# A change to a kernel

A Trainium2 kernel in raw Bass. Each change is traced through the code before it is run; then its result is given, and at the end why.

## The inputs

From the reference program:

~~~python
D_MODEL = 1024
BATCH = 1
SEQ = 128
DEPTH = 2
DEC_BATCH = 1
DEC_SEQ = 256
PAST_LEN = 128
GRID_W = 64
N_EVEN = (DEPTH + 1) // 2
N_ODD = DEPTH // 2
RMS_EPS = 1e-6
NEG_INF = -1e30
SSD_INNER = D_MODEL
SSD_HEADDIM = 64
SSD_HEADS = SSD_INNER // SSD_HEADDIM
SSD_GROUPS = 2
SSD_STATE = 128
SSD_CONV = 5
SSD_CHUNK = 128
SSD_XBC = SSD_INNER + 2 * SSD_GROUPS * SSD_STATE
HY_CH = D_MODEL
HY_ORDER = 2
HY_SHORT = 3
HY_BANDS = 16
HY_FEAT = 1 + 2 * HY_BANDS
HY_HID = 64
HY_MIN_DECAY = abs(math.log(1e-2) / 1.5)
HY_MAX_DECAY = abs(math.log(1e-2) / 0.3)
EVEN_IN = SSD_INNER + SSD_XBC + SSD_HEADS + 3 * HY_CH
EVEN_OUT = SSD_INNER + HY_CH
HEAD_DIM = 64
NA_HEADS = D_MODEL // 128
NA_WIDTH = NA_HEADS * HEAD_DIM
NA_WIN_R = 8
NA_WIN_C = 16
NA_QCB = 16
NA_KCB = NA_QCB + NA_WIN_C
MLA_HEADS = D_MODEL // 128
MLA_Q_RANK = D_MODEL // 4
MLA_KV_RANK = D_MODEL // 8
MLA_NOPE = 64
MLA_ROPE = 32
MLA_V = 64
MLA_QK = MLA_NOPE + MLA_ROPE
ROPE_FREQS = MLA_ROPE // 4
MOE_GROUPS = 4
~~~

The reference program's inputs, by name, type and shape:

~~~text
x_prompt: float32 [1, 128, 1024]
x_sample: float32 [1, 256, 1024]
state_ssd: float32 [1, 1, 2, 16, 64, 128]
cache_na_k: float32 [1, 1, 8, 128, 64]
cache_na_v: float32 [1, 1, 8, 128, 64]
cache_mla_ckv: float32 [1, 1, 128, 128]
cache_mla_krope: float32 [1, 1, 128, 32]
c: float32 [1, 1024]
c_ctx: float32 [1024]
w_ada: float32 [2, 1024, 6144]
b_ada: float32 [2, 6144]
norm_mix: float32 [2, 1024]
norm_ffn: float32 [2, 1024]
norm_final: float32 [1024]
ev_w_in: float32 [1, 1024, 5648]
ev_conv_w: float32 [1, 5, 1536]
ev_conv_b: float32 [1, 1536]
ssd_A_log: float32 [1, 2, 16]
ssd_dt_bias: float32 [1, 2, 16]
ssd_d: float32 [1, 16]
ssd_norm: float32 [1, 1024]
hy_conv_w: float32 [1, 3, 3072]
hy_conv_b: float32 [1, 3072]
hy_w1: float32 [1, 33, 64]
hy_b1: float32 [1, 64]
hy_w2: float32 [1, 64, 64]
hy_b2: float32 [1, 64]
hy_w3: float32 [1, 64, 4096]
hy_freq: float32 [1, 2, 64]
hy_bias: float32 [1, 2, 1024]
ev_w_out: float32 [1, 2048, 1024]
od_w_in: float32 [1, 1024, 1952]
mla_q_norm: float32 [1, 256]
mla_w_uq: float32 [1, 256, 768]
mla_kv_norm: float32 [1, 128]
mla_w_ukv: float32 [1, 128, 1024]
na_rel_bias: float32 [1, 8, 15, 31]
od_w_out: float32 [1, 1024, 1024]
moe_w_gr: float32 [2, 1024, 4]
moe_b_gr: float32 [2, 4]
moe_w_er: float32 [2, 1024, 32]
moe_b_er: float32 [2, 32]
moe_w_gate: float32 [2, 32, 1024, 256]
moe_w_up: float32 [2, 32, 1024, 256]
moe_w_down: float32 [2, 32, 256, 1024]
~~~

## The kernel

This version passes the check below. Parts that the changes do not touch are left out, as marked.

~~~python
from contextlib import ExitStack
import math
import numpy as np
import concourse.bass as bass
from concourse import mybir
F32 = mybir.dt.float32
I32 = mybir.dt.int32
BF16 = mybir.dt.bfloat16
ALU = mybir.AluOpType
ACT = mybir.ActivationFunctionType
AX_X = mybir.AxisListType.X
P = 128
D = 1024
KD = D // P
LP, LS = 128, 256
T = LP + LS
NT = T // P
# ... lines 18 to 26 left out
AH, AD = 8, 64
GRID_W, WIN_R, WIN_C = 64, 8, 16
ROPE = 32
QK = AD + ROPE
QR = 256
E, PERG, NG, HID = 32, 8, 4, 256
# ... lines 33 to 49 left out
def stream_plan():
# ... lines 51 to 60 left out
    second = [("od", b) for b in (3, 0, 1, 2)] + [("odout", b) for b in range(2)]
    return first, second
FIRST, SECOND = stream_plan()
LOADS = FIRST + SECOND
LOAD_AT = {n: k for k, n in enumerate(LOADS)}
SSD_NEXT = LOAD_AT[("hy", 0, 0)] + NSLOT - 1
SSD_SLOT = SSD_NEXT % NSLOT
HY_PARAMS = [len(FIRST) - 6, len(FIRST) - 7]
HY_SLOTS = [k % NSLOT for k in HY_PARAMS]
HY_LENT = (len(FIRST) - 5) % NSLOT
OUT_BANK = (6, 0, 1, 4, 5, 2, 3, 7)
FILTERS_AFTER = ("hy", 2, 5)
LAST_UTK, LAST_SPEC_S, LAST_INV = ("utk", *HYO[-1], 1), ("inv", *HYO[-1], 0, 0), ("inv", *HYO[-1], 1, 1)
assert len(FIRST) % NSLOT == 3 and len(SECOND) % NSLOT == 0 and 3 * PAIRS % NSLOT == 0
TURNS = [(kind, i, g) for kind in ("na", "ml") for g in range(AH // 2) for i in ("p", 0, 1)]
QUADS = [(t, q) for t in range(NT) for q in range(4)]
# ... lines 77 to 83 stand in the diff
ADA_ENDS = {(0, 3): 0, (0, 11): 4, (1, 11): 0}
def bank_plan():
    j = []
    def job(name, by, block=None, bank=None):
        j.append((name, by, block, bank))
    def ada(l, b):
        for i in range(2):
            job(("adaw", l, b + i), "act" if (l, b + i) in ADA_ENDS else "none", ("ada", l, b + i), ADA_BANK)
        if (l, b + 1) in ADA_ENDS:
            job(("ada", l, b + 1), "dve")
    def ada_after(name):
        l, *bs = ADA_AFTER.get(name, (0,))
        for b in bs:
            ada(l, b)
    def scaled(which, t, early="", own=(None, None)):
        job(("xn", which, t, 0), "act" + early, None, own[0])
        job(("xn", which, t, 1), "dve" + early, None, own[1])
# ... lines 101 to 124 left out
            if t < NT:
                for half in range(2):
                    job(("xtk", t, half), "act")
                job(("btk", t), "act")
            elif t == NT:
                for t in range(NT):
                    job(("wt", t), "act")
    job(("cb", 0), "dve")
    for step in range(-1, len(QUADS)):
        if step + 1 < len(QUADS):
            t, q = QUADS[step + 1]
            job(("E", t, q), "act")
        if step >= 0:
# ... lines 138 to 143 stand in the diff
            for g in range(2):
                job(("st0", i, g), "act") if i < 2 else job(("st", i - 2, g), "dve")
            if i == 0:
                for d in range(2):
                    for g in range(2):
                        job(("sinit", d, g), "act")
        if step in OFF_AFTER:
            for g in range(2):
                job(("off", *OFF_AFTER[step], g), "dve")
    for q in range(3):
        for c in range(KD):
            job(("hy", q, c), "act", ("hy", q, c // 4) if c % 4 == 3 else None, FILL_BANK[c] if (q, c) in ((0, 0), (0, 1)) else None)
            if (q, c) == (0, 1):
# ... lines 157 to 167 left out
        for t, bank in ((0, 6), (2, 7)):
# ... lines 169 to 198 left out
    def by_token(l, t, own):
        for h in range(2):
            job(("htk", l, t, h), "rows", None, own[h])
    def outward(name, which, l):
        def own(*banks):
            return tuple(OUT_BANK[b] for b in banks) if l == 0 else (None, None)
        for t in range(NT):
            for h in range(2):
# ... lines 207 to 210 left out
                if h == 0 and t:
                    scaled(which, t - 1, "", own(*((6, 7), (0, 1))[t - 1]))
                    if t == 2:
                        job(("lg", l, 0), "dve", None, own(2, 2)[0])
        job(("lg", l, 1), "dve", None, own(6, 6)[0])
        by_token(l, 0, own(3, 1))
        scaled(which, 2, "_chunks", own(7, 0))
        by_token(l, 1, own(2, 4))
        job(("lg", l, 2), "dve", None, own(5, 5)[0])
# ... lines 220 to 223 left out
        job(("tbl0", l), "dve", None, 5)
        job(("tbl", l), "dve", None, 6)
        job(("MOE", l), "none")
    def spread(l):
        job(("pick", l), "act", None, 7)
        for v in range(2):
            for h in range(2):
                job(("gff", l, v, h), "weighed", None, (0, 1, 2, 7)[2 * v + h])
        for t in range(NT):
            for h in range(2):
                job(("last", l, t, h), "dve", None, (3, 4, 5, 6, 3, 4)[2 * t + h])
    outward("wout", "ffn0", 0)
# ... lines 236 to 244 stand in the diff
            job(("lat", 3), "act")
        if c == 2:
            job(("ss", "q"), "act")
            job(("ss", "kv"), "act")
    job(("mctx",), "act")
    job(("ckvtok",), "act")
    for r in range(2):
        job(("qr", r), "act")
    for g in range(AH // 2):
        job(("qn", g), "act")
        job(("kn", g), "act")
    for t in range(4):
# ... lines 257 to 262 left out
    for t in range(NT):
        job(("v", t), "act", ("od", 2) if t == 2 else None, (6, 7, 4)[t])
# ... lines 265 to 290 left out
    at, held, banks, prior = 7, {}, [], []
    for i, (_, _, _, bank) in enumerate(PLAN):
# ... lines 293 to 314 left out
C_ID, C_LT, C_ONE, C_GT, C_LE, C_GE = (i * P for i in range(6))
# ... lines 316 to 377 left out
def build_kernel(nc, A, K, outs):
    with ExitStack() as ctx:
        sems = {}
        def S(name):
            if name not in sems:
                sems[name] = ctx.enter_context(nc.semaphore(name))
            return sems[name]
# ... lines 385 to 387 left out
        xR = sb("xR", [P, NT, D])
# ... lines 389 to 399 left out
        ar = sb("arena", [P, 19744])
        psum = ctx.enter_context(nc.psum_tensor("bank", [P, 8, 512], F32))
# ... lines 402 to 406 left out
        after, upto = cst[:, C_GT:C_GT + P], cst[:, C_LE:C_LE + P]
        before, since = cst[:, C_LT:C_LT + P], cst[:, C_GE:C_GE + P]
# ... lines 409 to 424 left out
        xn = {w: area(at, NT, D) for w, at in (("mix0", 8192), ("ffn0", 0), ("mix1", 14336), ("ffn1", 0))}
# ... lines 426 to 531 left out
        ob, xsT, hidT = area(0, D), area(D, D), area(18528, HID)
# ... lines 533 to 538 left out
        yg = [area(6144 + 2048 * t, 2, D) for t in range(NT)]
# ... lines 540 to 544 left out
        rsc_g, rsc_e = rsc[:, 140:152], rsc[:, 152:155]
# ... lines 546 to 551 left out
        ysw = scr[:, 612:618]
        diag0 = cst[:, C_GT:C_GT + NT * P].rearrange("p (t n) -> p t n", t=NT)
        pick_tok = area(18784, NT, P)
        pick_slot = area(19168, NT, P)
# ... lines 556 to 559 left out
        NORMS = ["mix0", "ffn0", "mix1", "ffn1", "final"]
        MOD_AT = {"mix0": (0, 0), "ffn0": (0, 24), "mix1": (1, 0), "ffn1": (1, 24)}
        def cols(t):
            return slice(t * P, (t + 1) * P)
        def wide(h):
            return slice(h * 512, (h + 1) * 512)
# ... lines 566 to 568 left out
        done = S("pe_done")
        taken = {x: S(x + "_took") for x in ("act", "dve", "rows", "turn")}
        def full(eng, *name):
            eng.wait_ge(done, JOB[name] + 1)
        def took(eng, *name):
# ... lines 574 to 576 left out
            if TAKER[i] == "weighed":
                eng.wait_ge(S("weighed"), 2 * NT * name[1] + 4 * name[2] + name[3] + 1)
# ... lines 579 to 589 left out
        def bank(*name):
            return banks[BANK[JOB[name]]]
# ... lines 592 to 600 left out
        def block_source(b):
# ... lines 602 to 612 left out
            if b[0] == "od":
# ... lines 614 to 616 left out
        def block_view(b):
            s = slot(LOAD_AT[b])
            if b == ("od", 3):
# ... lines 620 to 636 left out
        def _(sp):
            for t in range(NT):
                src = A["x_prompt"][0] if t == 0 else A["x_sample"][0, (t - 1) * P:t * P, :]
                sp.dma_start(xR[:, t, :], src).then_inc(S("x_in"), 16)
# ... lines 641 to 725 left out
            def row_loads(l, r):
# ... lines 727 to 730 left out
                for h in range(2):
                    sp.dma_start(yg[0][:, :, wide(h)], src[0][:, :, wide(h)]).then_inc(S("yg0%d" % h), 16)
                for t in range(1, NT):
                    sp.dma_start(yg[t], src[t]).then_inc(S("yg%d" % t), 16)
# ... lines 735 to 758 left out
        def _(pe):
# ... lines 760 to 767 left out
            def mm(out, lhsT, rhs, start, stop_):
                return nc.tensor.matmul(out, lhsT, rhs, start=start, stop=stop_, skip_group_check=True)
# ... lines 770 to 812 left out
            def scaled(which, t):
                for h in range(2):
                    ps = open_bank("xn", which, t, h)
                    pe.wait_ge(S("xn%d" % h), NT * NORMS.index(which) + t + 1)
                    for c in range(4):
                        last = tr(ps[:, cols(c)], xn[which][:, t, cols(4 * h + c)])
                    last.then_inc(done, 1)
# ... lines 820 to 964 left out
            def state_terms(t, d):
                took(pe, "sinit", 1, 1)
                if (t, d) != (1, 0):
                    took(pe, "st", 1, 1)
                for g in range(2):
                    ps = open_bank("off", t, d, g)
                    mm(ps[:, :], xbcT[:, KD + 2 + g, t * P:(t + 1) * P], sent[:, t + 1 if d else t - 1, g * 512:(g + 1) * 512], True, True)\
                        .then_inc(done, 1)
            def outputs(step, t, q):
                ps = open_bank("y", t, q)
                pe.wait_ge(S("mm"), step + 1)
                if t:
                    took(pe, "off", t, 1, 1)
# ... lines 978 to 990 left out
            def hy_ahead(n):
                for c, k in ahead[:n]:
                    if k == 0:
                        took(pe, *PLAN[PRIOR[JOB[("hy", 0, c)]]][0])
                    mm(bank("hy", 0, c)[:, 0:T], block_view(("hy", 0, 0))[:, k, c * P:(c + 1) * P], hT[:, k, :], k == 0, False)
                del ahead[:n]
            chunk_scores(0)
            arrived(("hy", 0, 0))
            for step in range(-1, len(QUADS)):
                if step + 1 < len(QUADS):
                    decays(step + 1, *QUADS[step + 1])
                hy_ahead(1 if step >= 0 else 2)
                if step >= 0:
# ... lines 1004 to 1009 stand in the diff
                if step in OFF_AFTER:
                    state_terms(*OFF_AFTER[step])
            def product(t, h, k):
                act_at = szT[:, k, cols(t)] if k < KD else hyT[:, k - KD, cols(t)]
                return mm(banks[OUT_BANK[2 * t + h]], act_at, block_view(("wout", k // 4))[:, k % 4, wide(h)], k == 0, k == 2 * KD - 1)
            def first_states():
                pe.wait_ge(S("yn"), KD)
                arrived(("wout", 0))
                arrived(("wout", 1))
                for h in range(2):
                    took(pe, *PLAN[PRIOR[JOB[("wout", 0, h)]]][0])
                    for k in range(KD):
                        product(0, h, k)
# ... lines 1023 to 1131 left out
            def after_half(l, t, h):
                if h == 0 and t:
                    scaled("ffn%d" % l, t - 1)
# ... lines 1135 to 1170 left out
            def last_norm(l):
                router(l, 1)
                by_token(l, 0)
                scaled("ffn%d" % l, 2)
# ... lines 1175 to 1197 left out
            def moe(l):
# ... lines 1199 to 1234 left out
                s = {x: S("%s%d" % (x, l)) for x in
                     ("x_ps", "x_act", "x_dve", "g_done", "gu_done", "hid", "ht_done", "ht_act", "down_done", "d_act", "d_dve")}
# ... lines 1237 to 1267 left out
                def down(n, b, place=None):
# ... lines 1269 to 1274 left out
                    if not (isinstance(n, int) and n == 0):
                        pe.wait_ge(s["d_act"], n)
                        pe.wait_ge(s["d_dve"], n)
# ... lines 1278 to 1302 left out
                def gates(v):
                    for h in range(2):
                        ps = open_bank("gff", l, v, h)
                        mm(ps[:, :], ones[0:1, :], gff_row[:, v, wide(h)], True, True).then_inc(done, 1)
# ... lines 1307 to 1312 left out
                last.then_inc(done, 1)
                down(n - 1, 0, 2)
                pe.wait_ge(S("rows_gff_in"), 16 * (2 * l + 1))
                pe.wait_ge(s["x_act"], n + 1)
                pe.wait_ge(s["x_dve"], n + 1)
                gates(0)
                pe.wait_ge(s["hid"], n)
                gate_up(n, 1, lambda: gates(1))
                turn_hidden(n, 1)
                down(n, 1)
                pe.wait_ge(s["hid"], 2 * r)
                pe.wait_ge(s["ht_act"], 2 * r)
                took(pe, "pick", l)
# ... lines 1326 to 1337 stand in the diff
                        ps = open_bank("gfin", h)
                        mm(ps[:, :], ones[0:1, :], gfin_row[:, wide(h)], True, True).then_inc(done, 1)
            moe(0)
            lat_w = block_view(("od", 3))
            def latent(c, t0, t1):
                for k in range(KD):
                    last = mm(bank("lat", c)[:, t0 * P:t1 * P], lat_w[:, k, c * P:(c + 1) * P], hT[:, k, t0 * P:t1 * P], k == 0, k == KD - 1)
                return last
            def first_tile(c):
                took(pe, *PLAN[PRIOR[JOB[("lat", c)]]][0])
                latent(c, 0, 1)
            scaled("mix1", 0)
            scaled("mix1", 1)
            mixer_input("mix1", 0)
            arrived(("od", 3))
            first_tile(0)
            first_tile(1)
            scaled("mix1", 2)
            first_tile(2)
            mixer_input("mix1")
            for c in range(3):
                open_bank("lat", c)
                latent(c, 1, NT).then_inc(done, 1)
            ps = open_bank("kr")
# ... lines 1362 to 1366 left out
            for c in range(8):
                if c % 4 == 0:
                    arrived(("od", c // 4))
                project(("qk", c), block_view(("od", c // 4)), c % 4 * P, hT)
                if c == 0:
                    ps = open_bank("lat", 3)
                    took(pe, "kr")
# ... lines 1374 to 1472 left out
            arrived(("od", 2))
            for t in range(NT):
                ps = open_bank("v", t)
                w = block_view(("od", 2))
# ... lines 1477 to 1494 left out
        def _(act):
# ... lines 1496 to 1512 left out
            def root(which, width):
                full(act, "ss", which)
                A_(rstd, bank("ss", which)[:, 0:T], ACT.Sqrt, bias=eps[:, 0:1], scale=1.0 / width).then_inc(taken["act"], 1)
            squared = [0]
            def squares(t, h):
                A_(unread, xR[:, t, wide(h)], ACT.Square, scale=D ** -0.5, accum_out=nsum[:, t, h:h + 1]).then_inc(S("xsq"), 1)
# ... lines 1519 to 1526 left out
            def scale(which, t):
                act.wait_ge(S("xrs"), NT * NORMS.index(which) + t + 1)
                A_(xn[which][:, t, 0:512], xR[:, t, 0:512], ACT.Copy, scale=nrs[:, t:t + 1]).then_inc(S("xn0"), 1)
            def take_scaled(which, t):
# ... lines 1531 to 1535 left out
                for c in range(4):
                    last = A_(hT[:, c, cols(t)], bank("xn", which, t, 0)[:, cols(c)], ACT.Identity, scale=gmod[:, i, c, v:v + 1],
# ... lines 1538 to 1562 left out
            for t in range(NT):
                for h in range(2):
                    squares(t, h)
                if t:
                    scale("mix0", t - 1)
            scale("mix0", NT - 1)
# ... lines 1569 to 1574 left out
            for g in range(2):
# ... lines 1576 to 1579 left out
                for c, t in FIRST_MOD["act"]:
                    k, v = 4 * g + c, min(t, 1)
                    A_(hT[:, k, cols(t)], bank("xn", "mix0", t, g)[:, cols(c)], ACT.Identity, scale=gmod[:, 0, k, v:v + 1],
# ... lines 1583 to 1599 left out
            A_(dtw[:, 1, :], dtw[:, 1, :], ACT.Exp).then_inc(S("dt_act"), 1)
# ... lines 1601 to 1603 left out
            A_(arow, arow, ACT.Exp).then_inc(S("dt_act"), 1)
            def ramps(n):
                t, q = QUADS[n]
                for d, (dst, m) in enumerate(((rfs[n % 2], upto), (rbs[n % 2], since))):
                    for j in range(4):
                        last = A_(dst[:, j, :], m, ACT.Copy, scale=dta[:, t, d, 4 * q + j:4 * q + j + 1])
# ... lines 1610 to 1612 left out
            for c in range(KD):
# ... lines 1614 to 1625 left out
                elif c == Z_SCAN + NT:
                    for t in range(NT):
                        full(act, "wt", t)
                        if t:
                            A_(eoff[:, t - 1, :], bank("wt", t)[:, 64:96], ACT.Exp)
                        A_(wexp[:, t, :], bank("wt", t)[:, 0:64], ACT.Exp).then_inc(taken["act"], 1)
# ... lines 1632 to 1645 left out
            for n, (t, q) in enumerate(QUADS):
# ... lines 1647 to 1649 left out
                A_(expEs[n % 2].rearrange("p h l -> p (h l)"), bank("E", t, q)[:, :], ACT.Exp).then_inc(taken["act"], 1)
# ... lines 1651 to 1715 left out
            def moe(l):
                which, name = "ffn%d" % l, ("wout", "odout")[l]
                for t in range(NT):
                    for h in range(2):
                        took(act, name, t, h)
                        if t == 0 and h == 0:
                            A_(spare, eps[:, 0:1], ACT.Sqrt)
                        squares(t, h)
                        if h == 0 and t:
                            take_scaled(which, t - 1)
                    scale(which, t)
                take_scaled(which, NT - 1)
                if l == 1:
                    act.wait_ge(S("cache_out"), 64)
                for t in range(NT):
                    for h in range(2):
                        full(act, "htk", l, t, h)
                        A_(htok[:, t, wide(h)], bank("htk", l, t, h)[:, :], ACT.Copy).then_inc(taken["rows"], 1)
# ... lines 1734 to 1743 stand in the diff
                     ("x_ps", "x_act", "x_dve", "gu_done", "silu", "hid", "ht_done", "ht_act", "down_done", "d_act", "d_dve")}
                def take_rows(n, b):
                    act.wait_ge(s["x_ps"], n + 1)
                    A_(xsT[:, 0:512], banks[0][:, :], ACT.Copy).then_inc(s["x_act"], 1)
                def take_gate(n, b):
                    act.wait_ge(s["gu_done"], n + 1)
                    if not (isinstance(n, int) and n < 2):
                        act.wait_ge(s["hid"], n - 1)
                    A_(sg[:, b, :], banks[2 + b][:, 0:HID], ACT.Silu).then_inc(s["silu"], 1)
                def take_hidden(n, b):
                    act.wait_ge(s["ht_done"], n + 1)
                    if not (isinstance(n, int) and n < 1):
                        act.wait_ge(s["down_done"], n)
                    A_(hidT, banks[4][:, 0:HID], ACT.Copy).then_inc(s["ht_act"], 1)
                def take_down(n, b, stored):
                    act.wait_ge(s["down_done"], n + 1)
                    act.wait_ge(S("stored%d_%d" % (l, 1 - b)), stored)
                    A_(ob[:, 0:512], banks[5][:, :], ACT.Copy).then_inc(s["d_act"], 1)
                take_rows(0, 0)
                take_gate(0, 0)
                take_rows(1, 1)
                take_hidden(0, 0)
                with act.Fori(0, r - 1) as i:
                    for b in range(2):
                        n = 2 * i + 1 + b
                        take_gate(n, 1 - b)
                        take_rows(n + 1, b)
# ... lines 1771 to 1788 stand in the diff
                    scale("mix1", 0)
                measure(1)
                if l == 0:
                    scale("mix1", 1)
                    take_scaled("mix1", 0)
                measure(2)
            moe(0)
            scale("mix1", 2)
            take_scaled("mix1", 1)
            take_scaled("mix1", 2)
            for c in range(3):
                full(act, "lat", c)
                A_(latT[:, c, :], bank("lat", c)[:, 0:T], ACT.Copy).then_inc(taken["act"], 1)
            full(act, "kr")
            A_(krsum, bank("kr")[:, 0:T], ACT.Copy).then_inc(taken["act"], 1)
            took(act, "lat", 2)
# ... lines 1805 to 1807 left out
            for c in range(8):
# ... lines 1809 to 1811 left out
                if c == 0:
                    full(act, "lat", 3)
                    A_(krT[:, 0:T], bank("lat", 3)[:, 0:T], ACT.Copy).then_inc(taken["act"], 1)
                if c == 2:
                    root("q", QR)
                    full(act, "ss", "kv")
                    A_(rkv, bank("ss", "kv")[:, 0:T], ACT.Sqrt, bias=eps[:, 0:1], scale=1.0 / P).then_inc(taken["act"], 1)
# ... lines 1819 to 1844 left out
            def exps(n):
                kind, i, g = TURNS[n]
                b, w = n % 3, (1 if i == "p" else 3) * P
                scale = (AD if kind == "na" else QK) ** -0.5
# ... lines 1849 to 1851 left out
                for a in range(2):
                    A_(prob[b][:, a, 0:w], bank("score", n, a)[:, 0:w], ACT.Exp, bias=nrows[:, b, 1, a:a + 1], scale=scale,
# ... lines 1854 to 1880 left out
            for t in range(NT):
                dst = outs[0][0] if t == 0 else outs[1][0, (t - 1) * P:t * P, :]
                for h in range(2):
                    act.wait_ge(S("fin%d" % t), h + 1)
                    act.dma_start(dst[:, wide(h)], xR[:, t, wide(h)]).then_inc(S("y_out"), 16)
# ... lines 1886 to 1888 left out
        def _(dve):
            TT, TS, STT = nc.vector.tensor_tensor, nc.vector.tensor_scalar, nc.vector.scalar_tensor_tensor
            COPY, RED = nc.vector.tensor_copy, nc.vector.tensor_reduce
            link = Chain(dve, "dve_chain")
            mult, add, sub = ALU.mult, ALU.add, ALU.subtract
            def col(name, i):
                return par[:, PAR[name] + i:PAR[name] + i + 1]
            def take(ins):
                ins.then_inc(taken["dve"], 1)
# ... lines 1898 to 1901 left out
            def ada(l, b0):
                if (l, b0 + 1) in ADA_ENDS:
# ... lines 1904 to 1908 left out
                    take(TT(mod[:, l, 4 * first:4 * (first + n), :].rearrange("p (b m) v -> p b m v", m=4), sums,
# ... lines 1910 to 1914 left out
            def gain(i, l, name, chunk0, last_block):
                took(dve, "ada", l, last_block)
                g = par[:, PAR[name] + l * KD:PAR[name] + (l + 1) * KD]
                STT(out=gmod[:, i, :, :], in0=mod[:, l, chunk0:chunk0 + KD, :], scalar=1.0, in1=over(g, 2),
                    op0=add, op1=mult).then_inc(S("gain"), 1)
                dve.wait_ge(S("gain"), i)
            def root(which, t):
# ... lines 1922 to 1925 left out
                if which != "final":
                    TS(xn[which][:, t, 512:D], xR[:, t, 512:D], nrs[:, t:t + 1], None, mult).then_inc(S("xn1"), 1)
# ... lines 1928 to 1939 left out
            def add_gated(name, l, t, h):
# ... lines 1941 to 1944 left out
                link(TT(ps[:, :], ps[:, :], grows[min(t, 1)][:, wide(h)], mult))
                take(TT(xR[:, t, wide(h)], xR[:, t, wide(h)], ps[:, :], add))
# ... lines 1947 to 1955 left out
            def first_mod(g):
# ... lines 1957 to 1960 left out
                take(TT(mod[:, 0, 0:16, :].rearrange("p (j g m) v -> p g j m v", j=2, g=2)[:, g], sums, over(bias, 2), add))
                took(dve, "ada", 0, g + 2)
                ks = slice(4 * g, 4 * g + 4)
                gains = STT(out=gmod[:, 0, ks, :], in0=mod[:, 0, 8 + 4 * g:12 + 4 * g, :], scalar=1.0,
# ... lines 1965 to 1975 left out
            for c in range(KX):
# ... lines 1977 to 1981 left out
                for k in range(1, TAPS):
                    last = STT(out=acc, in0=src[:, k:k + n], scalar=col("ev_conv_w", k * KX + c), in1=acc, op0=mult, op1=add)
# ... lines 1984 to 1992 left out
            take(last)
            took(dve, "dt")
            STT(out=dtw[:, 1, :], in0=dtw[:, 0, :], scalar=-1.0, in1=dtw[:, 0, :], op0=mult, op1=ALU.min).then_inc(S("dt_dve"), 1)
# ... lines 1996 to 1999 left out
            link(TT(dtw[:, 5, :], dtw[:, 1, :], dtw[:, 4, :], sub))
            dve.wait_ge(S("dt_act"), 3)
            link(TT(dtw[:, 5, :], dtw[:, 5, :], dtw[:, 3, :], add))
            link(STT(out=dts.rearrange("p d t h -> p (d t h)"), in0=dtw[:, 0, :], scalar=0.0, in1=dtw[:, 5, :], op0=ALU.max, op1=add))
            for d in range(2):
                last = STT(out=dta[:, :, d, :], in0=dts[:, d, :, :], scalar=-1.0, in1=over(arow[:, d, :], NT, False), op0=mult, op1=mult)
# ... lines 2006 to 2016 left out
            def enter_state(d):
                dst = (1, 2)[d]
                dve.wait_ge(S("entering"), d + 1)
                for g in range(2):
                    gs = slice(g * 512, (g + 1) * 512)
                    full(dve, "st", d, g)
                    take(TT(sent[:, dst, gs], sent[:, dst, gs], bank("st", d, g)[:, :], add))
            def chunk_scores(t):
# ... lines 2025 to 2027 left out
                take(TT(cbb, cps, over(since, 2, False), mult))
# ... lines 2029 to 2034 left out
            def state_terms(t, d):
                if d:
                    took(dve, "off", t, 0, 1)
                else:
                    dve.wait_ge(S("state_out"), 64)
                for g in range(2):
                    full(dve, "off", t, d, g)
                    ps = bank("off", t, d, g)[:, :]
                    at = d * HEADS + 8 * g
                    dst = ps if d else yoffs[t - 1][g]
                    scaled_by = TT(dst.rearrange("p (h c) -> p h c", h=8), ps.rearrange("p (h c) -> p h c", h=8),
                                   over(eoff[:, t - 1, at:at + 8], HDIM), mult)
                    if d:
                        link(scaled_by)
                        take(TT(yoffs[t - 1][g], yoffs[t - 1][g], ps, add))
                    else:
                        take(scaled_by)
            def decay_product(step, t, q):
                took(dve, "E", t, q)
                dve.wait_ge(S("m2_used"), step + 1)
                TT(mdecs[step % 2], mdecs[step % 2], expEs[step % 2], mult).then_inc(S("mm"), 1)
            chunk_scores(0)
            first_chunk_state()
            weigh(0, *QUADS[0])
            decay_product(0, *QUADS[0])
            for step, (t, q) in enumerate(QUADS):
                tt = slice(t * P, (t + 1) * P)
                if q == 3 and t + 1 < NT:
                    chunk_scores(t + 1)
# ... lines 2064 to 2069 stand in the diff
                    last = STT(out=ps[:, j, :], in0=xbcT[:, 2 * q + j, tt], scalar=par[:, PAR["ssd_d"] + 2 * q + j:PAR["ssd_d"] + 2 * q + j + 1],
                               in1=ps[:, j, :], op0=mult, op1=add)
                link(last)
                take(TT(szT[:, 2 * q:2 * q + 2, tt], szT[:, 2 * q:2 * q + 2, tt], ps, mult))
                if STATE_AFTER.get(step, 0) >= 2:
                    enter_state(STATE_AFTER[step] - 2)
                if step in OFF_AFTER:
                    state_terms(*OFF_AFTER[step])
            took(dve, "y", NT - 1, 3)
            took(dve, "ss", "ssd")
            link(nc.vector.reciprocal(rstd, rstd))
            def norm_product(k):
                STT(out=szT[:, k, :], in0=szT[:, k, :], scalar=col("ssd_norm", k), in1=rstd, op0=mult, op1=mult).then_inc(S("yn"), 1)
# ... lines 2083 to 2085 left out
            def filter_args(i):
# ... lines 2087 to 2092 left out
                take(TS(a, bank("f", i)[0:m, 0:T], fpar[0:m, 2 * i:2 * i + 1], fpar[0:m, 2 * i + 1:2 * i + 2], add, mult))
# ... lines 2094 to 2096 left out
                link(STT(out=a, in0=k, scalar=-two_pi_hi, in1=a, op0=mult, op1=add))
                link(STT(out=a, in0=k, scalar=-two_pi_lo, in1=a, op0=mult, op1=add))
                TS(a, a, 3.1415925, -3.1415925, ALU.min, ALU.max).then_inc(S("farg"), 1)
            n = T + 1
            for c in range(3 * KD):
# ... lines 2102 to 2106 left out
                link(STT(out=acc, in0=src[:, 1:1 + n], scalar=col("hy_conv_w", 3 * KD + c), in1=acc, op0=mult, op1=add))
                for v, (a, b) in enumerate(SEGS if q == 2 else (SEGS[0], (LP, 2 * P), (2 * P, T))):
                    to, v = dst[:, a:b], min(v, 1)
                    last = STT(out=backwards(to) if q < 2 and a == 2 * P else to, in0=src[:, 2 + a + v:2 + b + v],
# ... lines 2111 to 2126 left out
            def mirror(b, o):
# ... lines 2128 to 2131 left out
                take(TT(ut[:, 2, :], ps, ut[:, 2, :], sub))
            def prompt_response(b, o):
                dve.wait_ge(S("hypar1_in"), 16 * 3)
                full(dve, "H", b, o, 0)
                take(TT(hre[0], bank("H", b, o, 0)[:, :], hyb[:, b, o, :], add))
            def sample_response(b, o):
                full(dve, "G", b, o, 0)
                take(TT(geven, bank("G", b, o, 0)[:, :], hyb[:, b, o, :], add))
# ... lines 2140 to 2143 left out
                take(TT(hre[2], geven, ps, sub))
# ... lines 2145 to 2148 left out
                take(TT(him[2], ps, gsin, sub))
            def spectrum(turn, b, o, s, k):
# ... lines 2151 to 2161 left out
                TT(y0, y0, ytmp[:, :], sub)
                link(TT(y1, u0, him[i], mult))
                n = 3 * turn + i
                if turn + 1 < len(HYO):
                    if n >= 2:
                        dve.wait_ge(S("spec"), n - 1)
                    take(TT(yadd[n % 2], u1, hre[i], mult))
                else:
                    take(TT(ytmp[:, :], u1, hre[i], mult))
# ... lines 2171 to 2175 left out
            def prompt_gate(b, o):
                full(dve, "inv", b, o, 0, 0)
                dst = (p1T if o == 0 else hyT)[:, 4 * b:4 * b + 4, cols(0)]
                take(TT(dst, dst, by_chunk(bank("inv", b, o, 0, 0)[:, :]), mult))
            def sample_gate(b, o):
# ... lines 2181 to 2188 left out
                link(TT(mirrored, even, mirrored, sub))
                TT(near, near, by_chunk(ytmp[:, :]), mult)
                take(TT(far, far, by_chunk(mirrored), mult))
# ... lines 2192 to 2214 left out
            def moe(l):
                which, name = "ffn%d" % l, ("wout", "odout")[l]
                lg = rsc[:, 0:108].rearrange("p (t n) -> p t n", t=NT)
                gl, el = lg[:, :, 0:NG], lg[:, :, NG:NG + E]
                go = rsc[:, 108:120].rearrange("p (t g) -> p t g", t=NT)
                gm_, gs_, m1, m2_, w_ = (rsc[:, 120 + 4 * i:120 + 4 * i + NT] for i in range(5))
                def take_logits(t):
                    full(dve, "lg", l, t)
                    dve.wait_ge(S("router_in%d" % l), 16 * 5)
                    take(TT(lg[:, t, :], bank("lg", l, t)[:, 0:NG + E], rbias, add))
# ... lines 2225 to 2236 left out
                link(RED(gm_, gl, AX_X, ALU.max))
                first_of(go, gl, gm_, NG)
                pr = rsc[:, 184:280].rearrange("p (t g j) -> p t g j", t=NT, g=NG)
                link(TT(pr, el.rearrange("p t (g j) -> p t g j", g=NG), go.unsqueeze(3).to_broadcast([P, NT, NG, PERG]), mult))
# ... lines 2241 to 2244 left out
                link(RED(es, pr.rearrange("p t g j -> p t j g"), AX_X, add))
                link(RED(m1, es, AX_X, ALU.max))
                first_of(o1, es, m1, PERG)
                link(STT(out=e2, in0=o1, scalar=-BIG, in1=es, op0=mult, op1=add))
                link(RED(m2_, e2, AX_X, ALU.max))
                first_of(o2, e2, m2_, PERG)
                ohs = rsc[:, 376:568].rearrange("p (c t e) -> p c t e", c=2, t=NT)
                for c, o in enumerate((o1, o2)):
                    last = TT(ohs[:, c].rearrange("p t (g j) -> p t g j", g=NG), go.unsqueeze(3).to_broadcast([P, NT, NG, PERG]),
                              o.unsqueeze(2).to_broadcast([P, NT, NG, PERG]), mult)
                link(last)
                TT(rmask.rearrange("p (t e) -> p t e", t=NT), ohs[:, 0], ohs[:, 1], add).then_inc(S("chosen"), 1)
# ... lines 2257 to 2263 stand in the diff
                posn = rsc[:, 760:766]
                cm, cmp_ = rsc[:, 766:767], rsc[:, 768:774]
                for c in range(2):
                    last = TT(pp[:, c], pps, ohs[:, c], mult)
                link(last)
                link(RED(posn.rearrange("p (c t) -> p c t", c=2), pp, AX_X, add))
                def one_hot(slots):
                    for c in range(2):
                        for t in range(NT):
                            last = TS(onehots[c][:, t, slots], slotrow[:, slots], posn[:, c * NT + t:c * NT + t + 1], None, ALU.is_equal)
                        last.then_inc(S("onehot"), 1)
                for c in range(2):
                    TT(onehots[c][:, :, 0:CAP], over(slotrow[:, 0:CAP], NT, False), over(posn[:, c * NT:(c + 1) * NT], CAP), ALU.is_equal)\
                        .then_inc(S("onehot"), 1)
                take(RED(cm, bank("pos", l)[:, NT * E:(NT + 1) * E], AX_X, ALU.max))
                took(dve, "pos", l)
                link(TS(cmp_, thr, cm, float(PAIRS // 2), ALU.is_lt, mult))
                link(RED(cm, cmp_[:, 1:ROUNDS], AX_X, add))
                COPY(counti[:, :], cm).then_inc(S("trips%d" % l), 1)
                tb, sf = rsc[:, 780:876], rsc[:, 876:972]
                def table(name, first, n):
                    cs = slice(first, first + n)
                    ts = bank(name, l)[:, 0:3 * n].rearrange("p (r x) -> p r x", x=3)
                    full(dve, name, l)
                    link(RED(tb[:, cs], ts[:, :, 0:2], AX_X, add))
                    TS(tbli[:, cs], tb[:, cs], 4095.0, None, add).then_inc(S("table"), 1)
# ... lines 2290 to 2298 stand in the diff
                link(TT(ysw[:, NT:2 * NT], ysw[:, 0:NT], rsc_e, mult))
                r = trips(dve, l)
                table("tbl", PAIRS, (ROUNDS - 1) * PAIRS)
                took(dve, "tbl", l)
                link(TS(last_base, cm, float(CAP * 2 // PAIRS), None, mult))
                TS(last_pos, posn, last_base, None, sub)
                link(TT(last_w.rearrange("p (n e) -> p n e", e=2), ohs.rearrange("p c t e -> p (c t) e")[:, :, E - 2:E], over(ysw, 2), mult))
                COPY(scati, sf).then_inc(S("stores"), 1)
                s = {x: S("%s%d" % (x, l)) for x in
                     ("x_ps", "x_act", "x_dve", "gu_done", "silu", "hid", "ht_done", "ht_act", "down_done", "d_act", "d_dve")}
                def take_rows(n, b):
                    dve.wait_ge(s["x_ps"], n + 1)
                    COPY(xsT[:, 512:1024], banks[1][:, :]).then_inc(s["x_dve"], 1)
# ... lines 2312 to 2316 left out
                def take_down(n, b, stored):
                    dve.wait_ge(s["down_done"], n + 1)
                    dve.wait_ge(S("stored%d_%d" % (l, 1 - b)), stored)
                    COPY(ob[:, 512:1024], banks[6][:, :]).then_inc(s["d_dve"], 1)
                take_rows(0, 0)
                for t in range(NT):
                    for e in range(2):
                        for c, dst in enumerate((pick_tok, pick_slot)):
# ... lines 2325 to 2328 left out
                TT(pick_tok, pick_tok, pick_slot, add).then_inc(S("picked"), 1)
                take_up(0, 0)
                take_rows(1, 1)
                with dve.Fori(0, r - 1) as i:
                    for b in range(2):
                        n = 2 * i + 1 + b
                        take_up(n, 1 - b)
                        take_rows(n + 1, b)
                        take_down(n - 1, b, 16 * (i + b))
                n = 2 * r - 1
                take_down(n - 1, 0, 16 * (r - 1))
                take_up(n, 1)
                take_down(n, 1, 16 * r)
# ... lines 2342 to 2356 stand in the diff
                    combine(t, h)
                root(after_moe, 0)
                combine(2, 0)
                combine(2, 1)
                root(after_moe, 1)
            def top_scores(n):
                kind, i, g = TURNS[n]
                b, w = n % 3, (1 if i == "p" else 3) * P
                scale = (AD if kind == "na" else QK) ** -0.5
                for a in range(2):
                    full(dve, "score", n, a)
                if n >= 3:
                    took(dve, "score", n - 3, 1)
                b0 = BANK[JOB[("score", n, 0)]]
                link(RED(nrows[:, b, 0, :], psum[:, b0:b0 + 2, 0:w], AX_X, ALU.max))
                TS(nrows[:, b, 1, :], nrows[:, b, 0, :], -scale, None, mult).then_inc(S("negm"), 1)
# ... lines 2373 to 2380 left out
            def take_turned(n):
# ... lines 2382 to 2385 left out
                take(COPY(probT[n % 2][:, 1, 0:w], bank("turned", n, 1)[:, 0:w]))
            moe(0)
            take_scaled("mix1", 0)
            root("mix1", 2)
            for t in range(1, NT):
                take_scaled("mix1", t)
            took(dve, "lat", 3)
            dve.wait_ge(S("nactx_in"), 16 * 6)
            cos, sin = rope[:, 0, :], rope[:, 1, :]
            kr = krT[:, LP:T]
            link(nc.vector.stream_shuffle(krot, kr, SWAP))
            TT(krot, krot, sin, mult)
            link(TT(kr, kr, cos, mult))
            TT(kr, kr, krot, add).then_inc(S("roped"), 1)
# ... lines 2400 to 2402 left out
            for k in range(2):
                STT(out=latT[:, k, :], in0=latT[:, k, :], scalar=col("mla_q_norm", k), in1=rstd, op0=mult, op1=mult).then_inc(S("qn"), 1)
            took(dve, "ss", "kv")
            link(nc.vector.reciprocal(rkv, rkv))
            STT(out=ckvT[:, 0:T], in0=latT[:, 2, :], scalar=col("mla_kv_norm", 0), in1=rkv, op0=mult, op1=mult).then_inc(S("ckvn"), 1)
# ... lines 2408 to 2425 left out
            for t in range(NT):
                if t == 2:
                    root("final", t)
                for h in range(2):
                    if t == 0:
                        full(dve, "gfin", h)
                    STT(out=xR[:, t, wide(h)], in0=xR[:, t, wide(h)], scalar=nrs[:, t:t + 1], in1=bank("gfin", h), op0=mult, op1=mult)\
                        .then_inc(S("fin%d" % t), 1)
        @block.gpsimd
        def _(pool):
# ... lines 2436 to 2513 left out
            def moe(l):
# ... lines 2515 to 2551 left out
                def store(b):
                    nc.gpsimd.indirect_dma_start(outs_d[l], bass.IndirectOffsetOnAxis(ap=idxc[:, 2 + b:3 + b], axis=0), ob, None,
                                                 bounds_check=2 * T - 1, oob_is_err=False)\
                        .then_inc(S("stored%d_%d" % (l, b)), 16)
                def scatter(n, b):
                    pool.wait_ge(S("blank"), 16 * 4)
                    for who in ("d_act", "d_dve"):
# ... lines 2559 to 2572 left out
                pool.wait_ge(S("down_done%d" % l), 8)
                dma(gff_row, gates_d[l, 1].unsqueeze(0)).then_inc(S("rows_gff_in"), 16)
                if l == 1:
                    dma(gfin_row, A["norm_final"].unsqueeze(0)).then_inc(S("rows_gff_in"), 16)
                for n in range(2):
                    scatter(2 * r - 4 + n, n)
                n = 2 * r - 2
                gone, need = pool.to_reg(16 * r - 16), pool.to_reg(n + 1)
                pool.wait_ge(S("stores"), l + 1)
                pool.wait_ge(S("stored%d_0" % l), gone)
                nc.gpsimd.tensor_copy(idxc[:, 2:3], scati[:, bass.ds(n, 1)]).then_inc(S("sidx%d" % l), 1)
                pool.wait_ge(S("rows_out"), 16 * NT * (l + 1))
                pool.wait_ge(S("sidx%d" % l), need)
# ... lines 2586 to 2598 stand in the diff
            dma(rope, K["k_rope"]).then_inc(S("nactx_in"), 16)
            dma(rev, K["k_rev"]).then_inc(S("nactx_in"), 16)
            dma(quad, K["k_quad"]).then_inc(S("nactx_in"), 16)
            dma(ckctok, A["cache_mla_ckv"][0, 0]).then_inc(S("mctx_in"), 16)
            dma(krctok, A["cache_mla_krope"][0, 0].unsqueeze(1).to_broadcast([P, P // ROPE, ROPE])).then_inc(S("mctx_in"), 16)
            full(pool, "kr")
            wq = A["mla_w_uq"][0].rearrange("(k p) (h c) -> p k h c", p=P, h=AH)
            wkv = A["mla_w_ukv"][0].rearrange("p (h c) -> p h c", h=AH)
            for k in range(2):
                dma(wqr[:, k, :].rearrange("p (h c) -> p h c", h=AH), wq[:, k, :, AD:QK]).then_inc(S("wmla_in"), 16)
                dma(wqn[:, k, :].rearrange("p (h c) -> p h c", h=AH), wq[:, k, :, 0:AD]).then_inc(S("wmla_in"), 16)
            dma(wk.rearrange("p (h c) -> p h c", h=AH), wkv[:, :, 0:AD]).then_inc(S("wmla_in"), 16)
            dma(wv.rearrange("p (h c) -> p h c", h=AH), wkv[:, :, AD:2 * AD]).then_inc(S("wmla_in"), 16)
# ... lines 2612 to 2655 left out
~~~

## The check

Each version is built for the chip and then run in the instruction-level simulator with its race detector on. The run must end, and the outputs must be finite and agree with the reference within bounds. A version can fail by a data race, a semaphore race, a deadlock, NaN or inf, wrong values, a read of memory that it has not written, or a refusal by the build. The simulator fills memory that was never written with NaN and refuses most reads of bytes that still belong to an earlier tile.

## Change 1, to the kernel above

~~~diff
--- before.py
+++ after.py
@@ -77,7 +77,8 @@
 ADA_BANK = 7
 STATE_AFTER = {-1: 0, 0: 1, 1: 2, 2: 3}
 FILL_BANK = (ADA_BANK, ADA_BANK - 1)
-OFF_AFTER = {1: (1, 0), 3: (1, 1), 5: (2, 0), 6: (2, 1)}
+OFF_AFTER = {1: (1, 0), 5: (2, 0), 6: (2, 1)}
+OFF_AHEAD = {3: (1, 1)}
 HY_FILTERS = [(s, x, t) for s in range(2) for x in range(2) for t in range(s + 1)]
 Z_SCAN = 3
 FIRST_MOD = {"act": [(c, t) for c in range(4) for t in (0, 2)], "dve": [(c, 1) for c in range(4)]}
@@ -138,6 +139,9 @@
             t, q = QUADS[step]
             if q == 3 and t + 1 < NT:
                 job(("cb", t + 1), "dve")
+            if step in OFF_AHEAD:
+                for g in range(2):
+                    job(("off", *OFF_AHEAD[step], g), "dve")
             job(("y", t, q), "dve")
         if step in STATE_AFTER:
             i = STATE_AFTER[step]
@@ -236,9 +240,9 @@
     moe(0)
     spread(0)
     for t in range(NT):
-        scaled("mix1", t)
+        scaled("mix1", t, own=((0, 1), (5, 6), (3, 4))[t])
     for c in range(4):
-        job(("lat", c) if c < 3 else ("kr",), "act", ("od", 3) if c == 3 else None)
+        job(("lat", c) if c < 3 else ("kr",), "act", ("od", 3) if c == 3 else None, (0, 1, 2, 7)[c])
     for c in range(8):
         job(("qk", c), "act", ("od", c // 4) if c % 4 == 3 else None)
         if c == 0:
@@ -1004,6 +1008,8 @@
                     t, q = QUADS[step]
                     if q == 3 and t + 1 < NT:
                         chunk_scores(t + 1)
+                    if step in OFF_AHEAD:
+                        state_terms(*OFF_AHEAD[step])
                     outputs(step, t, q)
                 if step in STATE_AFTER:
                     chunk_state(STATE_AFTER[step])
@@ -1326,12 +1332,13 @@
                 for t in range(NT):
                     for h in range(2):
                         ps = open_bank("last", l, t, h)
-                        pe.wait_ge(S("yg0%d" % h if t == 0 else "yg%d" % t), 16 * (l + 1))
-                        if t == 1:
-                            pe.wait_ge(s[("d_act", "d_dve")[h]], 2 * r)
-                        mm(ps[:, :], diag0[:, t, :], yg[t][:, 0, wide(h)], True, False)
+                        if t:
+                            pe.wait_ge(S("yg%d" % t), 16 * (l + 1))
+                            if t == 1:
+                                pe.wait_ge(s[("d_act", "d_dve")[h]], 2 * r)
+                            mm(ps[:, :], diag0[:, t, :], yg[t][:, 0, wide(h)], True, False)
                         pe.wait_ge(s[("d_act", "d_dve")[h]], 2 * r)
-                        mm(ps[:, :], pick_slot[:, t, :], ob[:, wide(h)], False, True).then_inc(done, 1)
+                        mm(ps[:, :], pick_slot[:, t, :], ob[:, wide(h)], t == 0, True).then_inc(done, 1)
                 if l == 1:
                     pe.wait_ge(S("rows_gff_in"), 48)
                     for h in range(2):
@@ -1734,10 +1741,9 @@
                     took(act, "htk", l, t, 1)
                     act.dma_start(rows_d[l][cols(t), :], htok[:, t, :]).then_inc(S("rows_out"), 16)
                 A_(scr[:, 510:511], eps[:, 0:1], ACT.Exp)
-                act.wait_ge(S("gl"), l + 1)
+                act.wait_ge(S("gl"), 2 * l + 2)
                 A_(rsc_g, rsc_g, ACT.Exp).then_inc(S("ge"), 1)
-                act.wait_ge(S("el"), l + 1)
-                A_(rsc_e, rsc_e, ACT.Exp).then_inc(S("ee"), 1)
+                A_(rsc_e, rsc_e, ACT.Exp).then_inc(S("ge"), 1)
                 A_(spare, eps[:, 0:1], ACT.Silu)
                 r = trips(act, l)
                 s = {x: S("%s%d" % (x, l)) for x in
@@ -1771,18 +1777,21 @@
                         take_down(n - 1, b, 16 * (i + b))
                         take_hidden(n, 1 - b)
                 n = 2 * r - 1
-                for t in range(NT):
+                for t in range(1, NT):
                     A_(diag0[:, t, :], ident, ACT.Copy, scale=ysw[:, t:t + 1])
                 full(act, "pick", l)
                 A_(pick_slot, bank("pick", l)[:, 0:T].rearrange("p (t n) -> p t n", t=NT), ACT.Copy).then_inc(taken["act"], 1)
                 take_down(n - 1, 0, 16 * (r - 1))
                 take_gate(n, 1)
                 take_hidden(n, 1)
+                for h in range(2):
+                    act.wait_ge(S("yg0%d" % h), 16 * (l + 1))
+                    A_(yg[0][:, 0, wide(h)], yg[0][:, 0, wide(h)], ACT.Copy, scale=ysw[:, 0:1]).then_inc(S("first_choice"), 1)
                 take_down(n, 1, 16 * r)
                 A_(spare, eps[:, 0:1], ACT.Sqrt)
                 def measure(t):
                     for h in range(2):
-                        act.wait_ge(S("xup2") if t == 2 else S("xup"), 2 * l + h + 1 if t == 2 else 4 * l + 2 * t + h + 1)
+                        act.wait_ge(S("xup2") if (t, h) == (2, 1) else S("xup"), l + 1 if (t, h) == (2, 1) else 5 * l + 2 * t + h + 1)
                         squares(t, h)
                 measure(0)
                 if l == 0:
@@ -2064,6 +2073,8 @@
                 if step + 1 < len(QUADS):
                     weigh(step + 1, *QUADS[step + 1])
                     decay_product(step + 1, *QUADS[step + 1])
+                if step in OFF_AHEAD:
+                    state_terms(*OFF_AHEAD[step])
                 full(dve, "y", t, q)
                 ps = bank("y", t, q)[:, 0:2 * P].rearrange("p (j l) -> p j l", j=2)
                 for j in range(2):
@@ -2257,7 +2268,7 @@
                 TT(rtok.rearrange("p c t e x -> p (c t) e x"), ohs.rearrange("p c t e -> p (c t) e").unsqueeze(3).to_broadcast([P, 2 * NT, E, 3]),
                    entry.unsqueeze(2).to_broadcast([P, 2 * NT, E, 3]), mult)
                 TT(rsc_g.rearrange("p (t g) -> p t g", t=NT), gl, over(gm_, NG), sub).then_inc(S("gl"), 1)
-                TT(rsc_e, m2_, m1, sub).then_inc(S("el"), 1)
+                TT(rsc_e, m2_, m1, sub).then_inc(S("gl"), 1)
                 full(dve, "pos", l)
                 pps = bank("pos", l)[:, 0:NT * E].rearrange("p (t e) -> p t e", t=NT)
                 pp = rsc[:, 568:760].rearrange("p (c t e) -> p c t e", c=2, t=NT)
@@ -2290,9 +2301,8 @@
                     take(STT(out=sf[:, cs], in0=tb[:, cs], scalar=4095.0, in1=ts[:, :, 2], op0=add, op1=add))
                 table("tbl0", 0, PAIRS)
                 one_hot(slice(CAP, T))
-                dve.wait_ge(S("ge"), l + 1)
+                dve.wait_ge(S("ge"), 2 * l + 2)
                 link(RED(gs_, rsc_g.rearrange("p (t g) -> p t g", t=NT), AX_X, add))
-                dve.wait_ge(S("ee"), l + 1)
                 link(TS(w_, rsc_e, 1.0, None, add))
                 link(TT(w_, w_, gs_, mult))
                 link(nc.vector.reciprocal(ysw[:, 0:NT], w_))
@@ -2342,15 +2352,22 @@
                 def combine(t, h):
                     v = min(t, 1)
                     y = yg[t][:, 1, wide(h)]
-                    full(dve, "last", l, t, h)
-                    dve.wait_ge(S("yg0%d" % h if t == 0 else "yg%d" % t), 16 * (l + 1))
-                    take(STT(out=y, in0=y, scalar=ysw[:, NT + t:NT + t + 1], in1=bank("last", l, t, h), op0=mult, op1=add))
+                    if t == 0:
+                        dve.wait_ge(S("yg0%d" % h), 16 * (l + 1))
+                        dve.wait_ge(S("first_choice"), 2 * l + h + 1)
+                        link(STT(out=y, in0=y, scalar=ysw[:, NT + t:NT + t + 1], in1=yg[0][:, 0, wide(h)], op0=mult, op1=add))
+                        full(dve, "last", l, t, h)
+                        take(TT(y, y, bank("last", l, t, h), add))
+                    else:
+                        full(dve, "last", l, t, h)
+                        dve.wait_ge(S("yg%d" % t), 16 * (l + 1))
+                        take(STT(out=y, in0=y, scalar=ysw[:, NT + t:NT + t + 1], in1=bank("last", l, t, h), op0=mult, op1=add))
                     took(dve, "last", l, t, h)
                     if t < 2:
                         full(dve, "gff", l, v, h)
                     TT(y, y, bank("gff", l, v, h), mult).then_inc(S("weighed"), 1)
                     dve.wait_ge(S("weighed"), 2 * NT * l + 2 * t + h + 1)
-                    if t == 2:
+                    if (t, h) == (2, 1):
                         TT(xR[:, t, wide(h)], xR[:, t, wide(h)], y, add).then_inc(S("xup2"), 1)
                 after_moe = ("mix1", "final")[l]
                 for t, h in ((0, 0), (0, 1), (1, 0), (1, 1)):
@@ -2586,13 +2603,13 @@
                 for who in ("d_act", "d_dve"):
                     pool.wait_ge(S("%s%d" % (who, l)), need)
                 store(0)
-                for t in range(2):
-                    for h in range(2):
-                        pool.wait_ge(S("weighed"), 2 * NT * l + 2 * t + h + 1)
-                        nc.gpsimd.tensor_tensor(xR[:, t, wide(h)], xR[:, t, wide(h)], yg[t][:, 1, wide(h)], ALU.add)\
-                            .then_inc(S("xup"), 1)
+                for t, h in ((0, 0), (0, 1), (1, 0), (1, 1), (2, 0)):
+                    pool.wait_ge(S("weighed"), 2 * NT * l + 2 * t + h + 1)
+                    nc.gpsimd.tensor_tensor(xR[:, t, wide(h)], xR[:, t, wide(h)], yg[t][:, 1, wide(h)], ALU.add)\
+                        .then_inc(S("xup"), 1)
             moe(0)
-            pool.wait_ge(S("xup2"), 2)
+            pool.wait_ge(S("xup"), 5)
+            pool.wait_ge(S("xup2"), 1)
             dma(kctok.rearrange("p (h c) -> p h c", h=AH), A["cache_na_k"][0, 0].rearrange("h t c -> t h c")).then_inc(S("nactx_in"), 16)
             dma(vctok.rearrange("p (h c) -> p h c", h=AH), A["cache_na_v"][0, 0].rearrange("h t c -> t h c")).then_inc(S("nactx_in"), 16)
             dma(nmask, K["k_mask"].rearrange("i p n -> p i n")).then_inc(S("nactx_in"), 16)
~~~

### Trace

1. The hunks in order.
- `OFF_AFTER` loses step 3, and `OFF_AHEAD = {3: (1, 1)}` is new.
- The plan places the two "off" jobs of step 3 before `("y", 0, 3)`.
- "mix1" turns get banks (0,1), (5,6), (3,4); lat 0..2 and kr get 0, 1, 2, 7.
- PE calls `state_terms` before `outputs`.
- PE "last": tile 0 loses its diag product and starts with `pick_slot`.
- ACT: "gl" is waited to 2l+2, and "ee" folds into "ge".
- ACT: diag0 is made for t=1,2 only. `yg[0][:, 0]` is scaled in place with "first_choice". `measure` has new counts.
- DVE: state terms come ahead, "el" folds into "gl", the "ge" wait changes, and `combine` has a tile 0 path.
- Pool: five xR adds, then waits on xup 5 and xup2 1.

2. OFF_AHEAD, order across the three places. QUADS[3] is (0,3). The plan gives E4, cb1, off(1,1,0), off(1,1,1), y(0,3). PE runs `decays(4)`, `hy_ahead`, `chunk_scores(1)`, `state_terms(1,1)`, `outputs(3)`, which is the same order. DVE runs cb1, weigh 4, decay_product 4, state_terms, y. Each printed use of OFF_AFTER has its twin.

3. Is the entering state ready that early? PE waits `took(pe, "st", 1, 1)` and reads `sent[:, 2]`. STATE_AFTER[2]=3 makes DVE run `enter_state(1)` at the end of step 2, before anything of step 3. On DVE, d=1 needs `took(dve, "off", 1, 0, 1)`, taken at step 1. Both are behind it.

4. Can step 3 form a cycle? Before its off terms DVE now still has decay_product(4), which needs E4 from ACT and `m2_used` ≥ 5. The incrementer of `m2_used` is not printed; as decay_product(0) waits for 1 before any output, it is not a plain count of PE outputs. PE's off products need bank priors. The jobs just before are E3, y2, st(1,0), st(1,1), E4, cb1; DVE or ACT takes all of them without waiting for off or y3. The job count is unchanged, so a plain rotation gives later jobs the same banks and only swaps among off and y3. `outputs` at t=1 (step 4) waits for off(1,1,1), taken in step 3. No cycle shows.

5. Mix1 banks. The priors are: bank 0 gff(0,0), bank 1 gff(0,1), 5 and 6 last(1,h), 3 and 4 last(2,h). The took of gff is `weighed` ≥ 6l+4v+h+1. For v=0,h=0 that is 1, its sole reader (0,0). Lat 2 has prior gff(1,0), giving 5, the (2,0) product and that row's last reader. Kr has prior gff(1,1), giving 6. All hold.

6. Does first_tile wait on something behind PE? `first_tile(0)` and `(1)` wait for xn mix1 tile 0, halves 0 and 1. ACT takes half 0 inside moe after `scale("mix1", 1)`; DVE takes half 1 as its first act after moe(0), which ends with `root(after_moe, 1)`. Neither needs `scaled("mix1", 2)`. Banks 0..2 are written before scaled 2, which uses 3 and 4, so running ahead of plan order touches no common bank. The later `latent(c, 1, NT)` start clears bits but not the data of tile 0, and tile 0 is already complete.

7. Later automatic banks: scores read `psum[:, b0:b0+2]`, which needs adjacent banks. How own banks move the rotation, and the score jobs, stand in omitted lines. The V jobs have fixed banks (6, 7, 4). Ten jobs became fixed, an even number, but this place stays open from the print.

8. PE "last", tile 0. The ob product has start `t == 0`, so bank 3 or 4 is overwritten and not added to stale bits. The bank waits are kept: hid 2r and ht_act 2r precede. The ob read is guarded by `d_act`/`d_dve` ≥ 2r. For t=1, banks 5 and 6 still wait on take_down through the kept inner wait. For t=2, the diag product has start True. Diag0 for 1 and 2 is written by ACT before its pick take, and PE does `took(pe, "pick", l)`.

9. ACT's new wait on yg0 comes before `take_down(2r-1)`. Is that a cycle? Yg0 loads need the stored rows. Pool's last store needs d_act and d_dve ≥ 2r-1. ACT gives that in `take_down(n - 1, 0, ...)` ahead of the wait, and DVE gives its half likewise. PE's down(2r-1) needs ht_act, also given before. ACT's next take_down waits for stored_0 ≥ 16r anyway, so the old code blocked at nearly the same point. Should the omitted waits of `row_loads` ask d_act 2r, this would hang; nothing printed says so.

10. In-place scale of `yg[0][:, 0]`. ACT waits for the full DMA count 16(l+1) on the half's own semaphore. Ysw column 0 sits beside columns 1 and 2, which ACT already read for diag0. PE no longer reads yg[0]. DVE waits `first_choice` ≥ 2l+h+1: values 1,2 then 3,4, against two increments per layer. It also waits yg0, then computes y·w2 + w1·yg0 and links, then waits the bank and adds it. That equals the old diag sum. One PSUM operand only, and fp32 in SBUF, is legal.

11. After the tile 0 take, `took(dve, "last", ...)` waits for the TT, so the gff product reads a finished y. The same-engine read after write is thus covered by semaphores at both links.

12. gl and ge. DVE makes two gl increments per layer in order; ACT waits 2, then 4. ACT makes two ge increments and DVE waits 2, then 4. DVE issues both differences before waiting, so there is no cycle. Each semaphore has one incrementing engine, and the waited value is the layer's total.

13. Xup. Pool gives five per layer. `measure` waits 5l+2t+h+1: layer 0 gives 1..5 for (0,0)..(2,0), layer 1 gives 6..10. The (2,1) half waits xup2 ≥ l+1, with one per layer from DVE. Pool's final waits of 5 and 1 match layer 0.

14. Pool's add for (2,0) waits weighed ≥ 6l+5, which DVE's (2,0) product makes. DVE reaches it after `root(after_moe, 0)`, which needs ACT squares of tile 0 behind xup 2, already met. DVE's own (2,1) add touches columns 512 and up, disjoint. Readers of xR tile 2 half 0 are ACT's squares and scale, after xup 5l+5, and DVE's final STT, after `root("final", 2)`, which follows those squares. Yg[2] and xR are SBUF, legal for Pool. The Trainium skill's GPSIMD page warns that consecutive Pool instructions do not order its cores; here each reads other bytes, partition for partition.

15. Weighing up: every printed count balances, and each moved read has a wait. The riskiest access is DVE reading `yg[0][:, 0]` after ACT's rewrite, closed by `dve.wait_ge(S("first_choice"), 2 * l + h + 1)`. What remains is unseen: the row_loads waits, the rotation after the fixed banks, and hidden waiters of xup. The forecast is a pass.

Verdict before the run: it passes the check (chance of passing: 84 in 100).

### Result

The version passed the check. It also gave the right result on a Trainium2 chip.

## Why change 1 passed

A near version failed with a data race:

~~~text
RaceCondition: Single-core race (core 0)
WRITE(arena) without proper synchronization with prior op READ(arena) which is Pool instruction #159, but this WRITE is only synchronized with Pool instructions through #156. The current op is SDMA packets on SWDGE queue 0 (qPoolDynamic) engines 0,1,2,3,4,5,6,7,8,9,10,11,12,13,14,15 (#71 on engine 0).
Prior Instruction I-8588 :  PL TensorTensor wait:S[weighed]>=5 out=[dt.float32@xR_set+2048:[[3072, 128], [1, 512]]] in=[dt.float32@xR_set+2048:[[3072, 128], [1, 512]], dt.float32@arena_set+11264:[[19744, 128], [1, 512]]] op=AluOpType.add  update:S[xup]++1
[cut]
~~~

From that version to this one:

~~~diff
--- before.py
+++ after.py
@@ -2609,4 +2609,5 @@
                         .then_inc(S("xup"), 1)
             moe(0)
+            pool.wait_ge(S("xup"), 5)
             pool.wait_ge(S("xup2"), 1)
             dma(kctok.rearrange("p (h c) -> p h c", h=AH), A["cache_na_k"][0, 0].rearrange("h t c -> t h c")).then_inc(S("nactx_in"), 16)
~~~

The easiest place to break was the reuse of arena bytes after `moe(0)`. The change moves the `(2, 0)` residual add from DVE to Pool, so Pool now reads `yg[2][:, 1, wide(0)]`. Pool then issues DMAs such as `dma(kctok...)`, some of which write the arena. `pool.wait_ge(S("xup"), 5)` holds them until the fifth add has completed.

The near version lacked only that line. Its message names Pool instruction #159, which waits `S[weighed]>=5` and reads `arena_set+11264`. That offset is 6144 + 2*2048 + 1024, the second row of `yg[2]`, half 0. An SWDGE write to the arena was ordered with Pool only through #156. Which DMA it was is not printed; likely an early one after the wait. `xup2` ≥ 1 reports DVE's `(2, 1)` add, and that says nothing about Pool's.

The message shows the deciding rule at work: a DMA that Pool issues must be synchronized with Pool's earlier read of the bytes it overwrites, and this one was only synchronized with Pool instructions through #156. Program order on Pool therefore does not protect the read. The old kernel had both tile 2 adds on DVE, each incrementing `xup2`, and `pool.wait_ge(S("xup2"), 2)` covered them.

The trace in hindsight. The forecast was right. Step 13 came closest: its counts (five per layer, final waits 5 and 1) are correct, but it never says that `xup` ≥ 5 guards arena bytes against the following DMAs. Step 14's list of readers of xR tile 2 half 0 is incomplete, since `add_gated` in layer 1 and the final `act.dma_start` read it too, and the step omits the later writers of `yg[2]`'s bytes, and step 15 ranks `yg[0][:, 0]` as the riskiest access instead.

Step 6 is false: "Banks 0..2 are written before scaled 2". Only `first_tile(0)` and `first_tile(1)` precede `scaled("mix1", 2)`; `first_tile(2)`, bank 2, follows it.

Steps 4, 7 and 9 left open `m2_used`, the bank rotation with adjacent score banks, and the waits in `row_loads`; step 15 adds other waiters of `xup`. The passing check settles these for this version in the simulator.

To carry over. When an elementwise add moves to the engine that next issues DMAs, check that a wait (for instance on that add's own completion count) or an explicit drain shows the queue that the add has completed before any DMA that may overwrite the bytes it read; a semaphore from another engine's half does not cover it if that engine had not waited for the add before its increment, directly or through a chain of other engines' waits.
